# A change to a kernel

A Trainium2 kernel in raw Bass. Each change is traced through the code before it is run; then its result is given, and at the end why.

## The inputs

From the reference program:

~~~python
D_MODEL = 1024
BATCH = 1
SEQ = 512
DEPTH = 1
CHUNK = 64
Q_BLOCK = 128
MLA_HEADS = 8
MLA_NOPE = 64
MLA_ROPE = 32
MLA_QK = MLA_NOPE + MLA_ROPE
MLA_V = 64
Q_LORA = 256
KV_LORA = 128
ROPE_BASE = 10000.0
CA_HEADS = 8
CA_HEAD_DIM = 64
LEFT_CHUNKS = 8
BAND = (LEFT_CHUNKS + 1) * CHUNK
MAX_REL = 256
MLA_WIDTH = MLA_HEADS * MLA_V
CA_WIDTH = CA_HEADS * CA_HEAD_DIM
IN_WIDTHS = (Q_LORA, KV_LORA, MLA_ROPE, CA_WIDTH, CA_WIDTH, CA_WIDTH, D_MODEL, D_MODEL)
IN_WIDTH = Q_LORA + KV_LORA + MLA_ROPE + 3 * CA_WIDTH + 2 * D_MODEL
N_GROUPS = 4
EXPERTS_PER_GROUP = 8
N_EXPERTS = N_GROUPS * EXPERTS_PER_GROUP
TOP_K = 2
EXPERT_FF = 256
NORM_EPS = 1e-6
NEG_INF = -1e30
N_MOD = 6
D_MIX = 2 * D_MODEL
D_ATT = D_MIX // 2
ATT_HEAD_DIM = 64
ATT_HEADS = D_ATT // ATT_HEAD_DIM
ATT_STEPS = 128
DILATIONS = (1, 4, 16)
D_SSM = D_MIX - D_ATT
SSM_HEAD_DIM = 64
SSM_HEADS = D_SSM // SSM_HEAD_DIM
SSM_GROUPS = 2
SSM_STATE = 128
CONV_WIDTH = 4
CHUNK_2 = 128
NORM_EPS_2 = 1e-5
def setup_inputs(seed=0):
    out = dict(first_inputs(seed))
    for name, value in second_inputs(seed + 1).items():
        if name != "x":
            out[name + "_2"] = value
    return out
def setup_inputs(seed=0):
    import zlib
    import numpy as np
    out = dict(_drawn_inputs(seed))
    spreads = {}
    factors = {'g_mix': 3.245,
     'g_q': 8.0,
     'g_kv': 3.425,
     'b_re': 11.138,
     'conv_b_2': 3.549,
     'ln_b_2': 2.675,
     'b_rg': 5.2,
     'g_ffn': 2.872}
    for name, (base, spread) in spreads.items():
        noise = np.random.default_rng([zlib.crc32(name.encode()), seed]).standard_normal(out[name].shape)
        drawn = base * np.exp(spread * noise) if base else spread * noise
        out[name] = __import__('jax').numpy.asarray(drawn.astype(out[name].dtype))
    for name, factor in factors.items():
        out[name] = (out[name] * factor).astype(out[name].dtype)
    return out
~~~

## The kernel

This version passes the check below. Parts that the changes do not touch are left out, as marked.

~~~python
from contextlib import ExitStack
import numpy as np
import concourse.bass as bass
from concourse import mybir
F32 = mybir.dt.float32
F32R = mybir.dt.float32r
I32 = mybir.dt.int32
ALU = mybir.AluOpType
ACT = mybir.ActivationFunctionType
AX_X = mybir.AxisListType.X
P = 128
T = 512
TT = T // P
D = 1024
KT = D // P
RING = 8
HG = 8
EPS1, EPS2 = 1e-6, 1e-5
NEG = -1e30
MLA_SCALE = 96 ** -0.5
N_EXP, SLOTS = 32, 64
MAXPASS = T // SLOTS
MAX_QUADS = 12
ALPHA = 2.0 ** 0.25
SSM_H, SSM_P = 16, 64
N_PRE = 16 + 48 + 3 + 24 + 8
N_ADA = 48
PAIR_TILES = 12
N_POST = 8 * 3 + 12 + 8 + 8 + 16
V_NAMES = [("c", 8), ("b_ada", 48), ("g_mix", 8), ("g_ffn", 8), ("g_final", 8), ("g_q", 2), ("g_kv", 1),
# ... lines 31 to 36 left out
NV = _n
R_BR, R_DTB, R_ALOG, R_DSKIP, NR = 0, 36, 52, 68, 84
TWO_PI = 2 * np.pi
# ... lines 40 to 42 left out
ROUND = 12582912.0
def build(nc, xT_d, vec_d, rows_d, pos_d, rel_d, wr_d, wdt_d, pre_d, moe_d, post_d, out_d):
    ctx = ExitStack()
    with ctx:
        def sb(name, shape, dt=F32):
            return ctx.enter_context(nc.sbuf_tensor(name, shape, dt))
        def sem(name):
            return ctx.enter_context(nc.semaphore(name))
        def region(name, shape):
            with nc.sbuf_tensor(name, shape, F32) as f:
                pass
            return f, ctx.enter_context(nc.sbuf_tensor(name + "_r", shape, F32R))
        ring, ring_r = region("ring", [P, PAIR_TILES, D])
        RA = sb("RA", [P, KT, T])
        RB, RBr = region("RB", [P, KT, T])
        RC, RCr = region("RC", [P, KT, T])
        RD, RDr = region("RD", [P, KT, T])
        RE, REr = region("RE", [P, KT, T])
        RF, RFr = region("RF", [P, KT, T])
        RG, RGr = region("RG", [P, KT, T])
        RH, RHr = region("RH", [P, KT, T])
        SB = sb("SB", [P, 2, T])
        PB = sb("PB", [P, 2, T])
        PTB = sb("PTB", [P, 2, T])
        OTK = sb("OTK", [P, 2, T])
        SQ = sb("SQ", [P, 2, T])
        RINV = sb("RINV", [P, T])
        MASK = sb("MASK", [P, T])
        ident = sb("ident", [P, P])
# ... lines 72 to 83 left out
        ps = [ctx.enter_context(nc.psum_tensor(f"ps{i}", [P, T], F32)) for i in range(8)]
        ext_d = nc.dram_tensor("ext_scratch", [HG, 640], F32, kind="Internal").ap()
# ... lines 86 to 96 left out
        def slot_weight(b):
            return small[:, 144 + b:145 + b]
        def prod(m):
            return RF[:, 4 + m % 2 * 2:6 + m % 2 * 2, :].rearrange("p a b -> p (a b)")
        def ada_sum(m):
            return RH[:, 7, m % 2 * P:(m % 2 + 1) * P]
        def nmax(n):
            return small[:, 140 + n % 4:141 + n % 4]
        def zbuf(i):
            return (SB, PB)[i % 4 // 2][:, i % 2, :]
# ... lines 107 to 113 left out
        RCf = RC[:, :, :].rearrange("p a b -> p (a b)")
        REf = RE[:, :, :].rearrange("p a b -> p (a b)")
        RFf = RF[:, :, :].rearrange("p a b -> p (a b)")
        RDf = RD[:, :, :].rearrange("p a b -> p (a b)")
        RHf = RH[:, :, :].rearrange("p a b -> p (a b)")
        RGf = RG[:, :, :].rearrange("p a b -> p (a b)")
        h2tok = RCf.rearrange("p (t d) -> p t d", t=TT)
        posm = RFf[:, 0:(MAXPASS * N_EXP + 1) * TT]
        combr = RFf[:, 1040:1040 + N_EXP * TT]
        Zh, Zl = (RBr[:, 4 * i:4 * i + 4, :].rearrange("p (a b) c -> p a (b c)", a=2) for i in range(2))
        OH = REf[:, 0:1024].rearrange("p (a t s) -> p a t s", a=2, t=TT)
        OHW = REf[:, 1024:2048].rearrange("p (a t s) -> p a t s", a=2, t=TT)
        St = REr[:, 4:6, :]
        hid = REf[:, 3072:3584].rearrange("p (a f) -> p a f", a=2)
        hidT = REf[:, 3584:4096].rearrange("p (a f s) -> p a f s", a=2, f=2)
        Xg = RHf[:, 0:2048].rearrange("p (a k s) -> p a k s", a=2, k=KT)
        sg = RHf[:, 2048:2560].rearrange("p (a x) -> p a x", a=2)
        ranked = OTK[:, 1, 384:512].rearrange("p (a u) -> p a u", a=2)
# ... lines 132 to 182 left out
        acc = sem("acc")
        ev = [sem("ev0"), sem("ev1")]
# ... lines 185 to 204 left out
        list_ok = sem("list_ok")
        oh_ready = sem("oh_ready")
        ohw_ready = sem("ohw_ready")
        pool_w = sem("pool_w")
        got = sem("got")
        st_t = sem("st_t")
        x_ev = sem("x_ev")
        sg_done = sem("sg_done")
        hid_done = sem("hid_done")
        z_hi = sem("z_hi")
        z_ev = sem("z_ev")
        st_ev = sem("st_ev")
        y_full = sem("y_full")
        y_ev = sem("y_ev")
        x2_ok = sem("x2_ok")
        lnm_ok = sem("lnm_ok")
        dt_full = sem("dt_full")
        mod_ok = sem("mod_ok")
        rope_ok = sem("rope_ok")
        ang_ok = sem("ang_ok")
        pos_in = sem("pos_in")
        mask_mem = sem("mask_mem")
        lat_raw = sem("lat_raw")
        ropeb = sem("ropeb")
        zero_ok = sem("zero_ok")
        y0_ok = sem("y0_ok")
        ext_ok = sem("ext_ok")
        h2t_ok = sem("h2t_ok")
        sp1 = sem("sp1")
        sp2 = sem("sp2")
        xg_ok = sem("xg_ok")
        yd_full = sem("yd_full")
        yo_full = sem("yo_full")
        st_full = sem("st_full")
        mixp = sem("mixp")
        ba_base = sem("ba_base")
        bias_used = sem("bias_used")
        adt_ok = sem("adt_ok")
        conv_in = sem("conv_in")
        conv_ok = sem("conv_ok")
        xbc_ok = sem("xbc_ok")
        cs_full = sem("cs_full")
        cs_ok = sem("cs_ok")
        cb_full = sem("cb_full")
        cb_ok = sem("cb_ok")
        csb_full = sem("csb_full")
        dd_ok = sem("dd_ok")
        ee_ok = sem("ee_ok")
        mm_ok = sem("mm_ok")
        xgd_ok = sem("xgd_ok")
        yst_full = sem("yst_full")
        state_ok = sem("state_ok")
        y_tok = sem("y_tok")
        zt_ok = sem("zt_ok")
        mixn = sem("mixn")
        r_ok = sem("r_ok")
        mod_h = sem("mod_h")
        sel_ok = sem("sel_ok")
        flip_full = sem("flip_full")
        flip_ev = sem("flip_ev")
# ... lines 265 to 271 left out
        def V(name, i=0, n=1):
            return vec[:, V_AT[name] + i:V_AT[name] + i + n]
        def slot(n):
            return ring[:, n % RING, :]
        def part(m):
            return ring_r[:, RING + m % 2, :]
        def remainder(m):
            return ring_r[:, RING + 2 + m % 2, :]
        M_S1, M_G, M_O, M_Q2, M_XBC, M_Z, M_OUT = 0, 12, 36, 44, 60, 72, 88
        def arrival(m):
            if m < M_Q2:
                n = 16 + 3 * m if m < M_G else 67 + m - M_G
                return w_in[n % RING], 16 * (n // RING + 1), slot(n)
            n = m - M_Q2 if m < M_XBC else 24 + m - M_XBC
            return w_in2[(N_PRE + n) % RING], 16 * (n // RING + 1), slot(N_PRE + n)
        def used(m):
            for first, e in ((M_Z, PE_ZA), (M_XBC, PE_XBC), (M_Q2, PE_Q2), (M_O, PE_O)):
                if first <= m < M_OUT:
                    return acc, e + m - first + 1
            if m >= M_OUT:
                i = (m - M_OUT) // 2
                return (acc, PE_OUT + i + 1) if m % 2 else (half_used, i + 1)
            return (acc, PE_S1 + m + 1) if m < M_G else (g_used, m - M_G + 1)
        def ada_tile(m):
            return m if m < 16 else 17 + (m - 16) // 2 * 3 + (m - 16) % 2
        ADA_DVE = range(1, 16, 3)
        def product(m):
            if m in ADA_DVE:
                return prod_dve, m // 3 + 1
            return prod_ok, m + 1 - len([d for d in ADA_DVE if d < m])
        def freed_pre(n):
            if n < 16:
                return product(n)
            if n < 64:
                i, r = (n - 16) // 3, (n - 16) % 3
                if r:
                    return product(15 + 2 * i + r)
                return (w_split, i + 1) if i < 12 else (acc, PE_S1 + i + 1)
            if n < 67:
                return acc, PE_U + (4, 8, 16)[n - 64]
            return w_split, n - 67 + M_G + 1
        def freed_post(n):
            if 16 <= n < 24:
                return acc, PE_Q2 + n + 1
            return w_split, (n + M_Q2 if n < 16 else n - 24 + M_XBC) + 1
        def moe_slot(j):
            return (N_PRE + j) % RING if j < RING else j
        PE_S1 = 0
        PE_U = PE_S1 + 16
        PE_OT = PE_U + 16
        PE_O = PE_OT + 8
        PE_H = PE_O + 8
        PE_Q2 = PE_H + 8
        PE_OT2 = PE_Q2 + 24
        PE_XBC = PE_OT2 + 8
        PE_XT = PE_XBC + 12
        PE_BT = PE_XT + 8
        PE_YT = PE_BT + 2
        PE_ZA = PE_YT + 8
        PE_ZS = PE_ZA + 8
        PE_OUT = PE_ZS + 8
        assert all(e % 2 == 0 for e in (PE_U, PE_OT, PE_O, PE_H, PE_Q2, PE_OT2, PE_XBC, PE_XT, PE_BT, PE_YT, PE_ZA))
        def bank(e):
            return ps[6 + e % 2]
        def half(ap, h):
            return ap[(h % 2) * 64:(h % 2) * 64 + 64, h // 2, :]
        bias_hc = RG
        def group_ops(g):
            if g == 0:
                return (lambda h, t: half(qbT, h)[:, t * P:(t + 1) * P], lambda h, w: half(kbT, h)[:, 0:w],
                        lambda h, j: vb[:, j, h * 64:h * 64 + 64], lambda h: bias_hc[:, h, :])
            if g == 1:
                return (lambda h, t: RD[:, h, t * P:(t + 1) * P], lambda h, w: RE[:, h, 0:w],
                        lambda h, j: va[:, j, h * 64:h * 64 + 64], lambda h: MASK[:, :])
            o = (g - 2) * HG
            return (lambda h, t: half(RC, h + o)[:, t * P:(t + 1) * P], lambda h, w: half(RD, h + o)[:, 0:w],
                    lambda h, j: v2[:, j, (h + o) * 64:(h + o) * 64 + 64], lambda h: bias_hc[:, h, :])
        Z_SPLIT = ((), (0, 1), (2, 3, 4), (5, 6, 7))
        OT_DST = [obT, oaT, RB[:, 0:4, :], RB[:, 4:8, :]]
        ORDER = list(range(TT))
        UNITS = [(o, h) for o in range(TT) for h in range(HG)]
        NU = len(UNITS)
        def ot_event(g, o):
            return (PE_OT if g < 2 else PE_OT2) + (g % 2) * TT + o
        ST_H1, ST_Q, ST_KV, ST_H2 = 0, 8, 10, 11
        ST_F, ST_AT, ST_SS, ST_VAR = 19, 27, 35, 43
# ... lines 358 to 360 left out
        def _(sp):
# ... lines 362 to 374 left out
            for j in range(PAIR_TILES):
                if j < RING:
                    sp.wait_ge(*freed_pre(N_PRE + j - RING))
                elif j == RING:
                    sp.wait_ge(acc, PE_O + KT)
                sp.dma_start(ring[:, moe_slot(j), :], moe_d[bass.ds(at[j % 2] * 6 + j // 2, 1)].squeeze(0)).then_inc(
                    w_moe[j], 16)
            with sp.Fori(1, n_quads * 2) as p:
# ... lines 383 to 399 left out
        def _(pe):
            mm = nc.tensor.matmul
            e_state = [0]
            def free_bank(e):
                assert e == e_state[0], (e, e_state[0])
                e_state[0] += 1
                if e >= 2:
                    pe.wait_ge(ev[e % 2], e // 2)
            def arrive(n):
                pe.wait_ge(w_in[n % RING], 16 * (n // RING + 1))
            def arrive2(n):
                s = (N_PRE + n) % RING
                pe.wait_ge(w_in2[s], 16 * (n // RING + 1))
            def column(e, w, x, free=None):
                free_bank(e)
                k_n = free or KT
                for k in range(k_n):
                    last = mm(bank(e)[:, :], w[:, k * P:(k + 1) * P], x(k), start=(k == 0), stop=(k == k_n - 1))
                last.then_inc(acc, 1)
            def split_tile(out, m, x, first=True, last=True, ready=None, n_k=KT):
                xh, xl = x
                pe.wait_ge(w_split, m + 1)
                for k in range(n_k):
                    if ready:
                        pe.wait_ge(ready[0], ready[1] + k + 1)
                    w = slice(k * P, (k + 1) * P)
                    mm(out, part(m)[:, w], xh(k), start=first and k == 0, stop=False)
                    mm(out, part(m)[:, w], xl(k), start=False, stop=False)
                    ins = mm(out, remainder(m)[:, w], xh(k), start=False, stop=last and k == n_k - 1)
                return ins
            def split_column(e, m, x, ready=None):
                free_bank(e)
                split_tile(bank(e)[:, :], m, x, ready=ready).then_inc(acc, 1)
            def two(hi, lo):
                return (lambda k: hi[:, k, :]), (lambda k: lo[:, k, :])
            def column_tok(e, w, x):
                free_bank(e)
                for t in range(TT):
                    for k in range(KT):
                        last = mm(bank(e)[:, t * P:(t + 1) * P], x(k)[:, t * P:(t + 1) * P],
                                  w[:, k * P:(k + 1) * P], start=(k == 0), stop=(k == KT - 1))
                last.then_inc(acc, 1)
            def stats(at, n, b, ks=None):
                for k in ks or range(n):
                    pe.wait_ge(sq_ready, at + k + 1)
                    mm(ps[b][:, :], ones[:, :], SQ[:, (at + k) % 2, :], start=(k == 0),
                       stop=(k == n - 1)).then_inc(sq_used, 1)
            def ada(m, b, base):
                pe.wait_ge(red_ok, m + 1)
                mm(ps[b][:, m - base:m - base + 1], ada_sum(m), ones[:, 0:1], start=True, stop=True).then_inc(ada_done, 1)
            def hT(k):
                return RB[:, k, :]
            def attend(g):
                ql, kr, vv, _ = group_ops(g)
                def scores(u):
                    o, h = UNITS[u]
                    t = ORDER[o]
                    n = g * NU + u
                    if n >= 2:
                        pe.wait_ge(biased, n - 1)
                    w = (t + 1) * P
                    mm(ps[n % 2][:, 0:w], ql(h, t), kr(h, w), start=True, stop=True).then_inc(s_full, 1)
                def turn(u):
                    o, h = UNITS[u]
                    t = ORDER[o]
                    n = g * NU + u
                    pe.wait_ge(p_ready, n + 1)
                    if n >= 2:
                        pe.wait_ge(pt_ready[n % 2], n // 2)
                    for j in range(t + 1):
                        last = nc.tensor.transpose(ps[2 + n % 2][:, j * P:(j + 1) * P],
                                                   PB[:, n % 2, j * P:(j + 1) * P], ident[:, :])
                    last.then_inc(pt_full, 1)
                def values(u):
                    o, h = UNITS[u]
                    t = ORDER[o]
                    n = g * NU + u
                    i = g * TT + o
                    pe.wait_ge(pt_ready[n % 2], n // 2 + 1)
                    if h == 0 and i >= 2:
                        pe.wait_ge(o_ready, i - 1)
                    for j in range(t + 1):
                        last = mm(ps[4 + i % 2][:, h * 64:h * 64 + 64], PTB[:, n % 2, j * P:(j + 1) * P], vv(h, j),
                                  start=(j == 0), stop=(j == t))
                    last.then_inc(pv_done, 1)
                def outputs(o):
                    i = g * TT + o
                    e = ot_event(g, o)
                    free_bank(e)
                    pe.wait_ge(o_ready, i + 1)
                    for c in range(4):
                        last = nc.tensor.transpose(bank(e)[:, c * P:(c + 1) * P], OTK[:, i % 2, c * P:(c + 1) * P],
                                                   ident[:, :])
                    last.then_inc(acc, 1)
# ... lines 494 to 533 left out
            for t in range(TT):
                e = PE_U + 12 + t
                free_bank(e)
                mm(bank(e)[:, :], kvnT[:, t * P:(t + 1) * P], slot(n + 2)[:, 512:1024], start=True,
                   stop=True).then_inc(acc, 1)
            pe.wait_ge(ev[0], PE_OT // 2)
            pe.wait_ge(ev[1], PE_OT // 2)
# ... lines 541 to 583 left out
            for i in range(KT):
# ... lines 585 to 593 left out
                for c in range(4):
                    last = nc.tensor.transpose(bank(e)[:, c * P:(c + 1) * P], hT(hf * 4 + c)[:, t * P:(t + 1) * P],
                                               ident[:, :])
                last.then_inc(acc, 1)
            pe.wait_ge(mask_ok, 1)
            for t in range(TT):
# ... lines 600 to 617 left out
                    last = mm(ps[5][0:1, 64 + i * SLOTS:64 + (i + 1) * SLOTS], sel[:, 2 * i + hf:2 * i + hf + 1],
                              ranked[:, hf, :], start=(hf == 0), stop=(hf == 1))
            last.then_inc(list_full, 1)
            pe.wait_ge(ev[0], PE_Q2 // 2)
            pe.wait_ge(ev[1], PE_Q2 // 2)
            pe.wait_ge(route_ok, 1)
            pe.wait_ge(list_ok, 1)
            n_quads = pe.value_load(nqi[0:1, 0:1], min_val=1, max_val=MAX_QUADS)
            pe.sem_inc(got, 2)
            pe.sem_inc(st_t, 2)
            pe.sem_inc(y_full, 1)
            pe.sem_inc(ht_done, 2)
            pe.sem_inc(moe_used, 2 * PAIR_TILES)
            def gather(b, q2):
                pe.wait_ge(oh_ready, b + 1 + q2)
                pe.wait_ge(x_ev, b + 1 + q2)
                for k in range(KT):
                    for t in range(TT):
                        last = mm(ps[k // 4][:, (k % 4) * P:(k % 4 + 1) * P], h2tok[:, t, k * P:(k + 1) * P],
                                  OH[:, b % 2, t, :], start=(t == 0), stop=(t == TT - 1))
                last.then_inc(got, 1)
            gather(0, 0)
            with pe.Fori(0, n_quads) as q:
                def arrive_pair(b, j):
                    pe.wait_ge(w_moe[j], 16 * (1 + b) + q * 32)
                def gate_up(b):
                    pe.wait_ge(x_ev, b + 2 + q * 2)
                    pe.wait_ge(ht_ev, b + 1 + q * 2)
                    for s in range(4):
# ... lines 647 to 656 left out
                def down(b):
                    pe.wait_ge(hid_done, b + 1 + q * 2)
                    for f in range(2):
                        last = nc.tensor.transpose(ps[2 + b][:, f * P:(f + 1) * P], hid[:, b, f * P:(f + 1) * P],
                                                   ident[:, :])
                    pe.wait_ge(ohw_ready, b + 2 + q * 2)
                    mm(ps[2 + b][:, 256:257], OHW[:, b, 0, :], ones[:, 0:1], start=True, stop=True).then_inc(ht_done, 1)
                    pe.wait_ge(ht_ev, b + 3 + q * 2)
                    for j in range(8, 12):
                        arrive_pair(b, j)
                    for hf in range(2):
                        pe.wait_ge(z_ev, 2 * b + hf + 1 + q * 4)
                        for f in range(2):
                            for u in range(2):
# ... lines 671 to 677 left out
                def turn_slots(b):
                    pe.wait_ge(y_ev, b + 1 + q * KT)
                    for t in range(TT):
                        last = nc.tensor.transpose(ps[6 + b][:, t * P:(t + 1) * P], OH[:, b, t, :], ident[:, :])
                    last.then_inc(st_t, 1)
# ... lines 683 to 724 left out
            for i in range(8):
# ... lines 726 to 728 left out
                for c in range(4):
                    last = nc.tensor.transpose(bank(e)[:, c * P:(c + 1) * P],
                                               RG[:, hf * 4 + c, t * P:(t + 1) * P], ident[:, :])
                last.then_inc(acc, 1)
            pe.wait_ge(xbc_ok, 12)
            for g in range(2):
                e = PE_BT + g
                free_bank(e)
                for t in range(TT):
                    last = nc.tensor.transpose(bank(e)[:, t * P:(t + 1) * P], RF[:, g, t * P:(t + 1) * P], ident[:, :])
                last.then_inc(acc, 1)
            pe.wait_ge(adt_ok, 1)
            for c in range(TT):
# ... lines 742 to 791 left out
            def mix_stats(i):
                stats(*((ST_AT, KT, 2) if i < KT else (ST_SS, KT, 3)), ks=[i % KT])
# ... lines 794 to 799 left out
            def mean(k):
                pe.wait_ge(r_ok, k + 1)
                return mm(ps[4][:, :], ones[:, :], RA[:, k, :], start=(k == 0), stop=(k == KT - 1))
# ... lines 803 to 813 left out
        def tok_dst(view, t, hf):
            return view[:, t, hf * T:(hf + 1) * T]
        def quad(ap):
            return ap.rearrange("p (a b) -> p a b", a=4)
# ... lines 818 to 830 left out
        def u_dst(c):
            b = bank(PE_U + c)
            if c < 4:
                return [(RD[0:64, 2 * c, :], b[0:64, :]), (RD[64:128, 2 * c + 1, :], b[64:128, :])], MLA_SCALE
            if c < 8:
                return [((OTK if c % 2 == 0 else PTB)[:, (c - 4) // 2, :], b[:, :])], MLA_SCALE
            if c < 12:
                j = c - 8
                return [(RE[0:64, 2 * j, :], b[0:64, :]), (RE[64:128, 2 * j + 1, :], b[64:128, :])], 1.0
            return [(va[:, c - 12, :], b[:, :])], 1.0
        def q2_dst(i):
            b = bank(PE_Q2 + i)
            if i < 8:
                return [(RC[:, i, :], b[:, :])], 0.125
            if i < 16:
                return [(RD[:, i - 8, :], b[:, :])], 1.0
            return [(v2[:, :, (i - 16) * P:(i - 15) * P], quad(b[:, :]))], 1.0
        def ot_dst(g, o):
            t = ORDER[o]
            return [(OT_DST[g][:, :, t * P:(t + 1) * P], quad(bank(ot_event(g, o))[:, :]))], 1.0
        def multiply_ada(queue, engine, m):
            n = ada_tile(m)
            queue.wait_ge(w_in[n % RING], 16 * (n // RING + 1))
            if m >= 2:
                queue.wait_ge(red_ok, m - 1)
            engine.tensor_tensor(prod(m).rearrange("p (k n) -> p k n", k=KT),
                                 slot(n).rearrange("p (k n) -> p k n", k=KT),
                                 cact.unsqueeze(2).to_broadcast([P, KT, P]), ALU.mult).then_inc(product(m)[0], 1)
        @block.scalar
        def _(act):
            A = nc.scalar.activation
            links = [0]
            def link(ins):
                links[0] += 1
                ins.then_inc(act_c, 1)
                act.wait_ge(act_c, links[0])
            def evict(e, what):
                pairs, scale = what
                act.wait_ge(acc, e + 1)
                for dst, src in pairs:
                    ins = A(dst, src, ACT.Copy, scale=scale)
                ins.then_inc(ev[e % 2], 1)
            def norm(idx, at, n, b, src, ready, eps):
                for k in range(n):
                    ready(k)
                    if at + k >= 2:
                        act.wait_ge(sq_used, at + k - 1)
                    A(SQ[:, (at + k) % 2, :], src(k), ACT.Square).then_inc(sq_ready, 1)
                root(idx, at, n, b, eps)
            def root(idx, at, n, b, eps):
                act.wait_ge(sq_used, at + n)
                if idx > 0:
                    act.wait_ge(rinv_used, idx)
                link(A(RINV[:, :], ps[b][:, :], ACT.Ln, scale=1.0 / (n * P), bias=eps))
                A(RINV[:, :], RINV[:, :], ACT.Exp, scale=-0.5).then_inc(rinv_ok, 1)
            def hi(m):
                s, count, tile = arrival(m)
                act.wait_ge(s, count)
                if m >= 2:
                    act.wait_ge(*used(m - 2))
                A(part(m), tile, ACT.Copy).then_inc(w_hi, 1)
            def attend(g):
                def evict_pt(u):
                    n = g * NU + u
                    if n % 2 == 0:
                        return
                    w = (ORDER[UNITS[u][0]] + 1) * P
                    act.wait_ge(pt_full, n + 1)
                    if n >= 2:
                        act.wait_ge(pv_done, n - 1)
                    A(PTB[:, 1, 0:w], ps[3][:, 0:w], ACT.Copy).then_inc(pt_ready[1], 1)
                for u in range(NU):
                    o, h = UNITS[u]
# ... lines 904 to 933 left out
            act.wait_ge(ext_out, 16)
            act.dma_start(RG[:, :, :], bass.AP(ext_d.tensor, 0, [[1, P], [640, HG], [1, T]])).then_inc(bias_in, 16)
            hi(0)
            hi(1)
            for k in range(KT + 1):
# ... lines 939 to 941 left out
                if k:
                    act.wait_ge(h_ok, k)
                    A(RDr[:, k - 1, :], RB[:, k - 1, :], ACT.Copy).then_inc(x_hi, 1)
            for i in range(16):
                if i + 2 < M_G:
# ... lines 947 to 971 left out
            for k in range(KT):
                A(REr[:, k, :], RH[:, k, :], ACT.Copy).then_inc(oab_hi, 1)
            for i in range(KT):
                if i >= 2:
# ... lines 976 to 984 left out
            def x1_ready(k):
                if k + 2 < KT:
                    hi(M_O + k + 2)
                act.wait_ge(x1_ok, k + 1)
            norm(3, ST_H2, KT, 2, lambda k: RA[:, k, :], x1_ready, eps1)
            for k in range(KT):
                act.wait_ge(mod_h, KT + k + 1)
                A(RB[:, k, :], RB[:, k, :], ACT.Identity, bias=mod[:, 24 + k:25 + k]).then_inc(h_ok, 1)
            for i in range(8):
                if i % 2:
                    e = PE_H + i
                    evict(e, ([(tok_dst(h2tok, i // 2, 1), bank(e)[:, :])], 1.0))
            act.wait_ge(sp1, 1)
            A(SB[:, 0, 32:52], SB[:, 0, 0:20], ACT.Exp).then_inc(sp2, 1)
            act.wait_ge(list_ok, 1)
            n_quads = act.value_load(nqi[0:1, 0:1], min_val=1, max_val=MAX_QUADS)
            act.sem_inc(x_ev, 1)
            act.sem_inc(z_ev, 2)
            act.sem_inc(ht_ev, 2)
            def gathered(b, q2, q24):
                act.wait_ge(got, b + 3 + q2)
                act.wait_ge(moe_used, PAIR_TILES * b + 8 + q24)
                A(Xg[:, b % 2, 0:4, :], quad(ps[0][:, :]), ACT.Copy)
                A(Xg[:, b % 2, 4:8, :], quad(ps[1][:, :]), ACT.Copy).then_inc(x_ev, 1)
            gathered(0, 0, 0)
            with act.Fori(0, n_quads) as q:
                def gate(b):
                    act.wait_ge(moe_used, PAIR_TILES * (b + 2) + 8 + q * (2 * PAIR_TILES))
                    A(sg[:, b, :], ps[2 + b][:, 0:256], ACT.Silu).then_inc(sg_done, 1)
                def turned_hidden(b):
                    act.wait_ge(ht_done, b + 3 + q * 2)
                    act.wait_ge(moe_used, PAIR_TILES * b + 12 + q * (2 * PAIR_TILES))
                    A(hidT[:, b, :, :], ps[2 + b][:, 0:256].rearrange("p (f s) -> p f s", f=2),
                      ACT.Copy)
                    A(slot_weight(b), ps[2 + b][:, 256:257], ACT.Copy).then_inc(ht_ev, 1)
                    act.wait_ge(ht_ev, b + 3 + q * 2)
                def downs(b):
                    act.wait_ge(y_full, 1 + q * KT)
                    act.wait_ge(dn_half, b + 1 + q * 2)
                    A(Zh[:, b, 0:T], ps[4][:, :], ACT.Copy, scale=slot_weight(b)).then_inc(z_hi, 1)
                    act.wait_ge(moe_used, PAIR_TILES * (b + 3) + q * (2 * PAIR_TILES))
                    A(Zh[:, b, T:D], ps[5][:, :], ACT.Copy, scale=slot_weight(b)).then_inc(z_hi, 1)
                def turned(b):
                    act.wait_ge(st_t, 3 + b + q * 2)
                    A(St[:, b, :], ps[6 + b][:, :], ACT.Copy).then_inc(st_ev, 1)
                gate(0)
                gathered(1, q * 2, q * (2 * PAIR_TILES))
                turned(0)
                turned(1)
                turned_hidden(0)
                downs(0)
                gate(1)
                gathered(2, q * 2, q * (2 * PAIR_TILES))
                turned_hidden(1)
                downs(1)
            hi(M_Q2)
            hi(M_Q2 + 1)
            norm(4, ST_F, KT, 2, lambda k: RA[:, k, :], lambda k: act.wait_ge(x1_ok, KT + k + 1), eps1)
            for k in range(KT):
                act.wait_ge(x2_ok, k + 1)
                A(RBr[:, k, :], RA[:, k, :], ACT.Copy).then_inc(x_hi, 1)
            for i in range(24):
                if i < 14:
# ... lines 1048 to 1055 left out
            for k in range(KT):
                A(RCr[:, k, :], RA[:, k, :], ACT.Copy).then_inc(x_hi, 1)
            act.wait_ge(pv_done, 4 * NU)
            for i in range(13):
                if i < 12:
                    hi(M_XBC + i + 2)
                    if i >= 2:
                        act.wait_ge(conv_ok, i - 1)
                    act.wait_ge(acc, PE_XBC + i + 1)
                    ins = A(convbuf[i % 2][:, 3:T + 3], bank(PE_XBC + i)[:, :], ACT.Copy)
                    ins.then_inc(ev[i % 2], 1)
# ... lines 1067 to 1083 left out
            for c in range(TT):
# ... lines 1085 to 1087 left out
                for k in Z_SPLIT[c]:
                    act.wait_ge(skip_ok, TT)
                    A(RCr[:, k, :], RA[:, k, :], ACT.Copy).then_inc(x_hi, 1)
            for i in range(8):
                if i % 2:
                    e = PE_YT + i
                    evict(e, ([(RH[:, 4:8, (i // 2) * P:(i // 2 + 1) * P], quad(bank(e)[:, :]))], 1.0))
            def mix_parts(dst, src, first):
                for k in range(KT):
                    act.wait_ge(mixn, first + k + 1)
                    A(dst[:, k, :], src[:, k, :], ACT.Copy).then_inc(x_hi, 1)
            for i in range(16):
                e = PE_ZA + i
                hi(M_Z + i + 2)
                if i >= 4:
                    act.wait_ge(mixp, i - 3)
                act.wait_ge(acc, e + 1)
                A(zbuf(i), bank(e)[:, :], ACT.Silu).then_inc(ev[e % 2], 1)
                if i == 12:
                    root(5, ST_AT, KT, 2, eps2)
# ... lines 1108 to 1115 left out
        def _(dve):
            v = nc.vector
            links = [0]
            def link(ins):
                links[0] += 1
                ins.then_inc(dve_c, 1)
                dve.wait_ge(dve_c, links[0])
            def evict(e, what):
                pairs, scale = what
                dve.wait_ge(acc, e + 1)
                for dst, src in pairs:
                    ins = v.tensor_scalar(dst, src, scale, None, ALU.mult) if scale != 1.0 else v.tensor_copy(dst, src)
                ins.then_inc(ev[e % 2], 1)
            def lo(m):
                dve.wait_ge(w_hi, m + 1)
                v.tensor_tensor(remainder(m), arrival(m)[2], part(m).bitcast(F32), ALU.subtract).then_inc(w_split, 1)
            def reduce_ada(m):
                dve.wait_ge(*product(m))
                if m >= 2:
                    dve.wait_ge(ada_done, m - 1)
                v.tensor_reduce(ada_sum(m), prod(m).rearrange("p (k n) -> p n k", k=KT), AX_X, ALU.add).then_inc(red_ok, 1)
            def attend(g):
                def evict_pt(u):
                    n = g * NU + u
                    if n % 2:
                        return
                    w = (ORDER[UNITS[u][0]] + 1) * P
                    dve.wait_ge(pt_full, n + 1)
                    if n >= 2:
                        dve.wait_ge(pv_done, n - 1)
                    v.tensor_copy(PTB[:, 0, 0:w], ps[2][:, 0:w]).then_inc(pt_ready[0], 1)
                def normalise(o):
                    i = g * TT + o
                    dve.wait_ge(pv_done, HG * (i + 1))
                    r = rsinv[:, 0:HG]
                    link(v.reciprocal(r, rowsum[:, (i % 2) * HG:(i % 2) * HG + HG]))
                    if i >= 2:
                        gg, tt = (i - 2) // TT, (i - 2) % TT
                        dve.wait_ge(acc, ot_event(gg, tt) + 1)
                    v.tensor_tensor(OTK[:, i % 2, :].rearrange("p (h c) -> p h c", h=HG),
                                    ps[4 + i % 2][:, :].rearrange("p (h c) -> p h c", h=HG),
                                    r.unsqueeze(2).to_broadcast([P, HG, 64]), ALU.mult).then_inc(o_ready, 1)
# ... lines 1158 to 1216 left out
            for k in range(KT):
                dve.wait_ge(x_hi, k + 1)
                v.tensor_tensor(REr[:, k, :], RB[:, k, :], RDr[:, k, :].bitcast(F32), ALU.subtract).then_inc(h_lo, 1)
            lo(1)
            for i in range(16):
# ... lines 1222 to 1249 left out
            link(v.tensor_scalar(sinT, sinT, V("sign"), None, ALU.mult))
            dve.wait_ge(acc, PE_S1 + M_G)
            link(v.tensor_tensor(SB[0:32, 0, :], krT[0:32, :], cosT[0:32, :], ALU.mult))
            link(v.tensor_tensor(SB[0:32, 1, :], krT[32:64, :], sinT[32:64, :], ALU.mult))
# ... lines 1254 to 1280 left out
            for k in range(KT):
                dve.wait_ge(oab_hi, k + 1)
                if k == 0:
                    dve.wait_ge(pv_done, 2 * NU)
                v.tensor_tensor(RFr[:, k, :], RH[:, k, :], REr[:, k, :].bitcast(F32), ALU.subtract).then_inc(oab_lo, 1)
            for i in range(KT):
                b = 4 * ((i + 1) % 2)
# ... lines 1288 to 1297 left out
                v.tensor_tensor(RHr[:, i, :], SB[:, i % 2, :], RDr[:, i, :].bitcast(F32),
                                ALU.subtract).then_inc(g_done, 1)
            for i in range(KT):
                e = PE_O + i
                if i + 2 < KT:
                    lo(M_O + i + 2)
                dve.wait_ge(acc, e + 1)
                v.scalar_tensor_tensor(RA[:, i, :], bank(e)[:, :], gt1h[:, i:i + 1], RA[:, i, :], ALU.mult,
                                       ALU.add).then_inc(x1_ok, 1)
# ... lines 1307 to 1315 left out
            def lane(a, n):
                return SB[:, 0, a:a + n]
            L = OTK[:, 1, 0:144].rearrange("p (t n) -> p t n", t=TT)
            dve.wait_ge(lg_raw, 1)
            v.tensor_copy(PTB[0:36, 0, :], ps[0][0:36, :]).then_inc(lg_sb, 1)
            dve.wait_ge(lg_full, 1)
            link(v.tensor_tensor(L, ps[1][:, 0:144].rearrange("p (t n) -> p t n", t=TT),
                                 rows[:, 0:36].unsqueeze(1).to_broadcast([P, TT, 36]), ALU.add))
            for i in range(8):
                if i % 2 == 0:
                    e = PE_H + i
                    evict(e, ([(tok_dst(h2tok, i // 2, 0), bank(e)[:, :])], 1.0))
            R = SB[:, 1, :]
            def r3(a, n):
                return R[:, a:a + TT * n].rearrange("p (t n) -> p t n", t=TT)
            def first_max(src, n, top, oh):
                link(v.tensor_reduce(top, src, AX_X, ALU.max))
                c = r3(256, n)
                link(v.tensor_tensor(c, src, top.unsqueeze(2).to_broadcast([P, TT, n]), ALU.is_equal))
                link(v.scalar_tensor_tensor(c, c, -64.0, iota64[:, 0:n].unsqueeze(1).to_broadcast([P, TT, n]),
                                            ALU.mult, ALU.add))
                link(v.tensor_reduce(R[:, 384:388], c, AX_X, ALU.min))
                link(v.tensor_tensor(oh, c, R[:, 384:388].unsqueeze(2).to_broadcast([P, TT, n]), ALU.is_equal))
# ... lines 1339 to 1352 left out
            link(v.tensor_tensor(lane(0, 16).rearrange("p (t n) -> p t n", t=TT), L[:, :, 0:4],
                                 gmax.unsqueeze(2).to_broadcast([P, TT, 4]), ALU.subtract))
            v.tensor_tensor(lane(16, 4), top2, top1, ALU.subtract).then_inc(sp1, 1)
            link(v.tensor_tensor(chosen, oh1, oh2, ALU.add))
            dve.sem_inc(mask_ok, 1)
# ... lines 1358 to 1367 left out
            def et(ap, p=0):
                return ap[:, p * P:(p + 1) * P].rearrange("p (e t) -> p t e", t=TT)
# ... lines 1370 to 1397 left out
            def one_hot(b, q2):
                dve.wait_ge(st_t, b + 1 + q2)
                if b:
                    dve.wait_ge(ohw_ready, b + q2)
                for u in range(2):
                    at = units[0:1, 0, bass.ds(q2 * 2 + 2 * b + u, 1)] if b else units[0:1, 0, u:u + 1]
                    block_no = dve.value_load(at, min_val=0, max_val=MAXPASS * N_EXP)
                    ins = v.tensor_tensor(OH[:, b % 2, :, u * SLOTS:(u + 1) * SLOTS],
                                          iota64[:, :].unsqueeze(1).to_broadcast([P, TT, SLOTS]),
                                          posm[:, bass.ds(block_no * TT, TT)].unsqueeze(2).to_broadcast([P, TT, SLOTS]),
                                          ALU.is_equal)
                ins.then_inc(oh_ready, 1)
            one_hot(0, 0)
            with dve.Fori(0, n_quads) as q:
                def hidden(b):
                    dve.wait_ge(sg_done, b + 1 + q * 2)
                    dve.wait_ge(ht_done, b + 1 + q * 2)
                    v.tensor_tensor(hid[:, b, :], sg[:, b, :], ps[2 + b][:, 256:512], ALU.mult).then_inc(hid_done, 1)
                def downs_rest(b):
                    for hf in range(2):
                        dve.wait_ge(z_hi, 2 * b + hf + 1 + q * 4)
                        half_d = slice(hf * T, (hf + 1) * T)
                        v.scalar_tensor_tensor(Zl[:, b, half_d], ps[4 + hf][:, :], slot_weight(b),
                                               Zh[:, b, half_d].bitcast(F32), ALU.mult, ALU.subtract).then_inc(z_ev, 1)
                one_hot(1, q * 2)
                hidden(0)
# ... lines 1424 to 1507 left out
            def heads(ap, o=0, n=8):
                return ap[:, o:o + n].unsqueeze(2).to_broadcast([P, n, 64])
            def h8(ap):
                return ap.rearrange("p (h c) -> p h c", h=8)
# ... lines 1512 to 1554 left out
            def mix_square(i):
                at = ST_AT + i
                dve.wait_ge(mixp, i + 1)
                dve.wait_ge(sq_used, at - 1)
                tile = RB[:, i, :] if i < KT else RH[:, i - KT, :]
                v.tensor_tensor(SQ[:, at % 2, :], tile, tile, ALU.mult).then_inc(sq_ready, 1)
            def mix_norm(idx, reg, gain):
                dve.wait_ge(rinv_ok, idx)
                for k in range(KT):
                    v.scalar_tensor_tensor(reg[:, k, :], reg[:, k, :], V(gain, k), RINV[:, :], ALU.mult,
                                           ALU.mult).then_inc(mixn, 1)
                dve.wait_ge(mixn, KT * (idx - 5))
                dve.sem_inc(rinv_used, 1)
# ... lines 1568 to 1575 left out
            for i in range(KT):
                e = PE_OUT + i
                if i + 1 < KT:
                    lo(M_OUT + 2 * i + 2)
                    lo(M_OUT + 2 * i + 3)
                dve.wait_ge(acc, e + 1)
                v.scalar_tensor_tensor(RA[:, i, :], RA[:, i, :], ALPHA, bank(e)[:, :], ALU.mult,
                                       ALU.add).then_inc(r_ok, 1)
# ... lines 1584 to 1595 left out
        def _(pool):
            g = nc.gpsimd
            links = [0]
            def link(ins):
                links[0] += 1
                ins.then_inc(pool_c, 1)
                pool.wait_ge(pool_c, links[0])
# ... lines 1603 to 1632 left out
            pool.wait_ge(prod_ok, N_ADA - len(ADA_DVE))
            pool.wait_ge(acc, PE_S1 + M_G)
            g.memset(RD[96:128, 0:8:2, :], 0.0)
            g.memset(RD[0:32, 1:8:2, :], 0.0)
# ... lines 1637 to 1643 left out
            for k in range(KT):
                link(g.tensor_copy(RGr[:, k, :], RB[:, k, :]))
                g.tensor_tensor(RCr[:, k, :], RB[:, k, :], RGr[:, k, :].bitcast(F32), ALU.subtract).then_inc(x_lo, 1)
            pool.wait_ge(acc, PE_O + KT)
            link(g.memset(RD[:, :, :], 0.0))
            pool.sem_inc(y0_ok, 1)
            pool.wait_ge(route_ok, 1)
            pool.wait_ge(list_ok, 1)
            n_quads = pool.value_load(nqi[0:1, 0:1], min_val=1, max_val=MAX_QUADS)
            pool.sem_inc(ohw_ready, 1)
            with pool.Fori(0, n_quads) as q:
                for b in range(2):
                    pool.wait_ge(ht_done, b + 1 + q * 2)
# ... lines 1657 to 1670 left out
            def remainders(dst, hi_r, src, first, ks):
                for k in ks:
                    pool.wait_ge(x_hi, first + k + 1)
                    g.tensor_tensor(dst[:, k, :], src[:, k, :], hi_r[:, k, :].bitcast(F32), ALU.subtract).then_inc(x_lo, 1)
            remainders(RFr, RBr, RA, 8, range(KT))
            g.iota(delta, [[-1, T]], base=T - P, channel_multiplier=1, allow_small_or_imprecise_dtypes=True)
# ... lines 1677 to 1718 left out
def _tiles(w):
    m = w.shape[1] // P
    return w.reshape(KT, P, m, P).transpose(2, 1, 0, 3).reshape(m, P, D)
def _cols(v):
    return v.reshape(-1, P).T
def kernel(**inputs):
# ... lines 1725 to 1761 left out
    parts = {"c": _cols(a["c"][0]), "b_ada": _cols(a["b_ada"][0]), "g_mix": _cols(a["g_mix"][0]),
# ... lines 1763 to 1767 left out
             "inv": np.tile(inv, 8)[:, None], "sign": np.tile(np.repeat(np.float32([-1, 1]), 16), 4)[:, None]}
# ... lines 1769 to 1775 left out
    for name in arrays:
        arrays[name] = np.ascontiguousarray(arrays[name])
        args.append(nc.dram_tensor(f"in_{name}", arrays[name].shape, mybir.dt.from_np(arrays[name].dtype),
                                   kind="ExternalInput").ap())
    args.append(nc.dram_tensor("outT", (D, T), F32, kind="ExternalOutput").ap())
# ... lines 1781 to 1784 left out
~~~

## The check

Each version is built for the chip and then run in the instruction-level simulator with its race detector on. The run must end, and the outputs must be finite and agree with the reference within bounds. A version can fail by a data race, a semaphore race, a deadlock, NaN or inf, wrong values, a read of memory that it has not written, or a refusal by the build. The simulator fills memory that was never written with NaN and refuses most reads of bytes that still belong to an earlier tile.

## Change 1, to the kernel above

~~~diff
--- before.py
+++ after.py
@@ -117,11 +117,14 @@
         RDf = RD[:, :, :].rearrange("p a b -> p (a b)")
         RHf = RH[:, :, :].rearrange("p a b -> p (a b)")
         RGf = RG[:, :, :].rearrange("p a b -> p (a b)")
-        h2tok = RCf.rearrange("p (t d) -> p t d", t=TT)
+        h2_hi, h2_lo = (r.rearrange("p (t a) c -> p t (a c)", t=TT) for r in (RCr, RGr))
+        h2_raw = RGf.rearrange("p (t d) -> p t d", t=TT)
         posm = RFf[:, 0:(MAXPASS * N_EXP + 1) * TT]
         combr = RFf[:, 1040:1040 + N_EXP * TT]
         Zh, Zl = (RBr[:, 4 * i:4 * i + 4, :].rearrange("p (a b) c -> p a (b c)", a=2) for i in range(2))
         OH = REf[:, 0:1024].rearrange("p (a t s) -> p a t s", a=2, t=TT)
+        OHr = REr[:, 0:2, :].rearrange("p a (t s) -> p a t s", t=TT)
+        Xs = RFf[:, 2048:4096].rearrange("p (a d) -> p a d", a=2)
         OHW = REf[:, 1024:2048].rearrange("p (a t s) -> p a t s", a=2, t=TT)
         St = REr[:, 4:6, :]
         hid = REf[:, 3072:3584].rearrange("p (a f) -> p a f", a=2)
@@ -208,6 +211,8 @@
         pool_w = sem("pool_w")
         got = sem("got")
         st_t = sem("st_t")
+        xs_ev = sem("xs_ev")
+        xt_done = sem("xt_done")
         x_ev = sem("x_ev")
         sg_done = sem("sg_done")
         hid_done = sem("hid_done")
@@ -223,9 +228,6 @@
         rope_ok = sem("rope_ok")
         ang_ok = sem("ang_ok")
         pos_in = sem("pos_in")
-        mask_mem = sem("mask_mem")
-        lat_raw = sem("lat_raw")
-        ropeb = sem("ropeb")
         zero_ok = sem("zero_ok")
         y0_ok = sem("y0_ok")
         ext_ok = sem("ext_ok")
@@ -237,10 +239,7 @@
         yo_full = sem("yo_full")
         st_full = sem("st_full")
         mixp = sem("mixp")
-        ba_base = sem("ba_base")
-        bias_used = sem("bias_used")
         adt_ok = sem("adt_ok")
-        conv_in = sem("conv_in")
         conv_ok = sem("conv_ok")
         xbc_ok = sem("xbc_ok")
         cs_full = sem("cs_full")
@@ -252,10 +251,8 @@
         ee_ok = sem("ee_ok")
         mm_ok = sem("mm_ok")
         xgd_ok = sem("xgd_ok")
-        yst_full = sem("yst_full")
         state_ok = sem("state_ok")
         y_tok = sem("y_tok")
-        zt_ok = sem("zt_ok")
         mixn = sem("mixn")
         r_ok = sem("r_ok")
         mod_h = sem("mod_h")
@@ -621,6 +618,7 @@
             pe.wait_ge(ev[0], PE_Q2 // 2)
             pe.wait_ge(ev[1], PE_Q2 // 2)
             pe.wait_ge(route_ok, 1)
+            pe.wait_ge(h2t_ok, KT)
             pe.wait_ge(list_ok, 1)
             n_quads = pe.value_load(nqi[0:1, 0:1], min_val=1, max_val=MAX_QUADS)
             pe.sem_inc(got, 2)
@@ -631,12 +629,20 @@
             def gather(b, q2):
                 pe.wait_ge(oh_ready, b + 1 + q2)
                 pe.wait_ge(x_ev, b + 1 + q2)
+                for hf in range(2):
+                    for t in range(TT):
+                        for h2 in (h2_hi, h2_lo):
+                            last = mm(ps[hf][:, :], OHr[:, b % 2, t, :], h2[:, t, hf * T:(hf + 1) * T],
+                                      start=(t == 0 and h2 is h2_hi), stop=(t == TT - 1 and h2 is h2_lo))
+                last.then_inc(got, 1)
+            def turn_gathered(b, q2):
+                pe.wait_ge(xs_ev, b + 1 + q2)
                 for k in range(KT):
-                    for t in range(TT):
-                        last = mm(ps[k // 4][:, (k % 4) * P:(k % 4 + 1) * P], h2tok[:, t, k * P:(k + 1) * P],
-                                  OH[:, b % 2, t, :], start=(t == 0), stop=(t == TT - 1))
-                last.then_inc(got, 1)
+                    last = nc.tensor.transpose(ps[k // 4][:, (k % 4) * P:(k % 4 + 1) * P],
+                                               Xs[:, b % 2, k * P:(k + 1) * P], ident[:, :])
+                last.then_inc(xt_done, 1)
             gather(0, 0)
+            turn_gathered(0, 0)
             with pe.Fori(0, n_quads) as q:
                 def arrive_pair(b, j):
                     pe.wait_ge(w_moe[j], 16 * (1 + b) + q * 32)
@@ -661,6 +667,7 @@
                                                    ident[:, :])
                     pe.wait_ge(ohw_ready, b + 2 + q * 2)
                     mm(ps[2 + b][:, 256:257], OHW[:, b, 0, :], ones[:, 0:1], start=True, stop=True).then_inc(ht_done, 1)
+                    turn_gathered(b + 1, q * 2)
                     pe.wait_ge(ht_ev, b + 3 + q * 2)
                     for j in range(8, 12):
                         arrive_pair(b, j)
@@ -990,10 +997,11 @@
             for k in range(KT):
                 act.wait_ge(mod_h, KT + k + 1)
                 A(RB[:, k, :], RB[:, k, :], ACT.Identity, bias=mod[:, 24 + k:25 + k]).then_inc(h_ok, 1)
-            for i in range(8):
-                if i % 2:
-                    e = PE_H + i
-                    evict(e, ([(tok_dst(h2tok, i // 2, 1), bank(e)[:, :])], 1.0))
+            for i in range(1, KT, 2):
+                e = PE_H + i
+                act.wait_ge(acc, e + 1)
+                A(h2_hi[:, i // 2, T:D], bank(e)[:, :], ACT.Copy)
+                A(h2_raw[:, i // 2, T:D], bank(e)[:, :], ACT.Copy).then_inc(ev[1], 1)
             act.wait_ge(sp1, 1)
             A(SB[:, 0, 32:52], SB[:, 0, 0:20], ACT.Exp).then_inc(sp2, 1)
             act.wait_ge(list_ok, 1)
@@ -1001,12 +1009,18 @@
             act.sem_inc(x_ev, 1)
             act.sem_inc(z_ev, 2)
             act.sem_inc(ht_ev, 2)
-            def gathered(b, q2, q24):
+            def gathered(b, q2):
                 act.wait_ge(got, b + 3 + q2)
+                for hf in range(2):
+                    ins = A(Xs[:, b % 2, hf * T:(hf + 1) * T], ps[hf][:, :], ACT.Copy)
+                ins.then_inc(xs_ev, 1)
+            def turned_gathered(b, q2, q24):
+                act.wait_ge(xt_done, b + 1 + q2)
                 act.wait_ge(moe_used, PAIR_TILES * b + 8 + q24)
                 A(Xg[:, b % 2, 0:4, :], quad(ps[0][:, :]), ACT.Copy)
                 A(Xg[:, b % 2, 4:8, :], quad(ps[1][:, :]), ACT.Copy).then_inc(x_ev, 1)
-            gathered(0, 0, 0)
+            gathered(0, 0)
+            turned_gathered(0, 0, 0)
             with act.Fori(0, n_quads) as q:
                 def gate(b):
                     act.wait_ge(moe_used, PAIR_TILES * (b + 2) + 8 + q * (2 * PAIR_TILES))
@@ -1028,14 +1042,16 @@
                     act.wait_ge(st_t, 3 + b + q * 2)
                     A(St[:, b, :], ps[6 + b][:, :], ACT.Copy).then_inc(st_ev, 1)
                 gate(0)
-                gathered(1, q * 2, q * (2 * PAIR_TILES))
+                gathered(1, q * 2)
                 turned(0)
                 turned(1)
                 turned_hidden(0)
+                turned_gathered(1, q * 2, q * (2 * PAIR_TILES))
                 downs(0)
                 gate(1)
-                gathered(2, q * 2, q * (2 * PAIR_TILES))
+                gathered(2, q * 2)
                 turned_hidden(1)
+                turned_gathered(2, q * 2, q * (2 * PAIR_TILES))
                 downs(1)
             hi(M_Q2)
             hi(M_Q2 + 1)
@@ -1324,7 +1340,7 @@
             for i in range(8):
                 if i % 2 == 0:
                     e = PE_H + i
-                    evict(e, ([(tok_dst(h2tok, i // 2, 0), bank(e)[:, :])], 1.0))
+                    evict(e, ([(h2_hi[:, i // 2, 0:T], bank(e)[:, :]), (h2_raw[:, i // 2, 0:T], bank(e)[:, :])], 1.0))
             R = SB[:, 1, :]
             def r3(a, n):
                 return R[:, a:a + TT * n].rearrange("p (t n) -> p t n", t=TT)
@@ -1402,7 +1418,7 @@
                 for u in range(2):
                     at = units[0:1, 0, bass.ds(q2 * 2 + 2 * b + u, 1)] if b else units[0:1, 0, u:u + 1]
                     block_no = dve.value_load(at, min_val=0, max_val=MAXPASS * N_EXP)
-                    ins = v.tensor_tensor(OH[:, b % 2, :, u * SLOTS:(u + 1) * SLOTS],
+                    ins = v.tensor_tensor(OHr[:, b % 2, :, u * SLOTS:(u + 1) * SLOTS],
                                           iota64[:, :].unsqueeze(1).to_broadcast([P, TT, SLOTS]),
                                           posm[:, bass.ds(block_no * TT, TT)].unsqueeze(2).to_broadcast([P, TT, SLOTS]),
                                           ALU.is_equal)
@@ -1647,6 +1663,11 @@
             pool.wait_ge(acc, PE_O + KT)
             link(g.memset(RD[:, :, :], 0.0))
             pool.sem_inc(y0_ok, 1)
+            for i in range(KT):
+                pool.wait_ge(ev[i % 2], (PE_H + i) // 2 + 1)
+                at = slice(i % 2 * T, i % 2 * T + T)
+                g.tensor_tensor(h2_lo[:, i // 2, at], h2_raw[:, i // 2, at], h2_hi[:, i // 2, at].bitcast(F32),
+                                ALU.subtract).then_inc(h2t_ok, 1)
             pool.wait_ge(route_ok, 1)
             pool.wait_ge(list_ok, 1)
             n_quads = pool.value_load(nqi[0:1, 0:1], min_val=1, max_val=MAX_QUADS)
~~~

### Trace

1. Hunks in order.
 - Views: `h2_hi` over `RCr`, `h2_lo` over `RGr` and `h2_raw` over `RGf` replace `h2tok`. `OHr` lies over `REr[:, 0:2]`, and `Xs` over `RFf[:, 2048:4096]`.
 - Semaphores: `xs_ev` and `xt_done` are added and eight names are removed.
 - PE: a wait `h2t_ok` >= 8 is added. `gather` now makes [slot, feature] rows in ps[0] and ps[1] with hi/lo passes. `turn_gathered` transposes `Xs` into the same banks, once before the loop and once inside `down`.
 - ACT: odd H evictions write `h2_hi` and `h2_raw`. `gathered` splits into `gathered` and `turned_gathered`.
 - DVE: even H evictions write both views, and `one_hot` writes `OHr`.
 - Pool: eight subtractions into `h2_lo`, each incrementing `h2t_ok`.

2. Shapes.
 - `RCr` is [128, 8, 512]. With t=4 the rearrange gives a=2 and [128, 4, 1024], so token tile t holds features 0..511 in row 2t and 512..1023 in row 2t+1.
 - `h2_raw` uses the same flat offsets t*1024+d over RG, so `h2_lo[:, i // 2, at]` is element for element the bytes of `h2_raw[:, i // 2, at]`.
 - `OHr` maps (a, t, s) to a*512+t*128+s, exactly `OH`. The F32 transposes in `turn_slots` therefore still see the one-hot values.
 - `Xs` is [128, 2, 1024] at 2048..4095. `posm` ends at 1028 and `combr` at 1168, so neither overlaps `Xs`.
 - No new allocation is made, so no space sum is needed.

3. Operand legality.
 - The matmul has stationary `OHr[:, b % 2, t, :]` (128 columns) and moving `h2[:, t, hf * T:...]` (512 columns), both F32R, into one 2 KiB bank. The output is 512 fp32, which the Trainium skill's PSUM page allows.
 - All three F32R views are written under F32R before use: `h2_hi` by ACT and DVE, `h2_lo` by Pool, `OHr` by DVE.
 - Pool touches only SBUF in its subtraction. No operand breaks a stated rule.

4. Accumulation. For hf=0 the first matmul (t=0, `h2_hi`) has start and the eighth (t=3, `h2_lo`) has stop. hf=1 is in ps[1], so the two groups do not share a bank. Each sum is one-hot times (hi + lo). The remainder restores what rounding to F32R dropped, so the gathered row is finite and close to the fp32 value.

5. H evictions and the `ev` count.
 - PE_H = 16+16+8+8 = 48. Event 48+i increments `ev[i % 2]` and brings it to (48+i)//2+1.
 - Pool waits for that number: i=0 gives 25 on ev[0], i=1 gives 25 on ev[1], i=7 gives 28 on ev[1].
 - Could a different increment meet it? Event e needs `acc` e+1, and PE issued e only after `ev[e % 2]` >= e//2, so increments on one parity are chained. Each wait is met by its own event.
 - On each engine the second copy carries the increment. ACT and DVE queues are strict FIFO. A queue order alone would not prove completion, but `evict` and the old `gathered` use the same last-instruction increment, and engine updates fire at completion of the later copy of an in-order pipeline.

6. In-place subtraction. Pool reads `h2_raw` and `h2_hi` after `ev`, then writes `h2_lo` on the same offsets of one instruction. PE waits `pe.wait_ge(h2t_ok, KT)`, which is 8 after eight increments, before any gather. No printed line otherwise increments `h2t_ok`.

7. Is RG free when `h2_raw` is written?
 - The earlier printed content is Pool's `RGr` high part of RB, with `RCr` its low part. Pool's read precedes `x_lo`, which feeds PE work issued before PE_O.
 - The evictions wait `acc` >= 49, so those matmuls have completed, because matmuls end in program order.
 - Names defined in the left-out lines may lie over `RGf`; that cannot be read here.

8. Is RG reused too early after the loop? Pool leaves its loop early, but `remainders(RFr, RBr, RA, 8, ...)` waits `x_hi` >= 9. ACT gives that only after its own loop, the norm over `x1_ok` and `x2_ok`. Those follow DVE's last y accumulation and so PE's last gather. RF (`Xs`) is protected by the same wait.

9. Loop prologue.
 - PE seeds got=2; ACT seeds x_ev=1.
 - `gather(0,0)` needs oh_ready 1 and x_ev 1, then got=3. `gathered(0,0)` waits 3 and sets xs_ev=1.
 - `turn_gathered(0,0)` waits 1, so ps[0] and ps[1] have been read before the transposes overwrite them. Then xt_done=1, `turned_gathered(0,0,0)` waits 1 and moe_used 8 (seeded 24), and x_ev=2.

10. Trip q=0.
 - `gate_up(0)` needs x_ev 2, which is met. `gather(1,0)` needs oh_ready 2 and x_ev 2, then got=4. ACT sets xs_ev=2.
 - In `down(0)`, after `ht_done`, `turn_gathered(1,0)` waits 2 and gives xt_done=2. ACT `turned_hidden(0)` needs only `ht_done`, issued before it; then `turned_gathered(1)` waits 2 and sets x_ev=3.
 - `gate_up(1)` needs 3. `gather(2,0)` needs x_ev 3, then got=5, xs_ev=3, xt_done=3, x_ev=4.
 - Trip q=3 shifts each by 6: `gate_up(0)` needs 8, and x_ev is 2+6=8. The last trip does the same one-ahead gather as before.

11. Could the PE call order, left out, deadlock this?
 - The old ACT ran `gathered(1)` and `turned(0/1)` before `turned_hidden(0)`, which `down(0)` awaits. So `gather(1)` and both `turn_slots` precede `down(0)`, and `xs_ev` is reachable.
 - The danger is `gate_up(1)` standing before `down(0)`. The counts speak against it: `gate(b)` waits 12(b+2)+8+24q, so 44 for b=1, which is 24 + all 12 of pair 0 + 8. That is the order gate_up(0), down(0), gate_up(1).
 - Nothing printed contradicts this.

12. Buffers in the loop.
 - `Xs[:,1]` is rewritten by `gathered(1)` only after ACT waited the previous `xt_done` for that half, and `Xs[:,0]` likewise.
 - Xg half 1 is guarded by moe_used 20+24q, the end of pair 2q-1's gate_up. Half 0 is guarded by 32+24q.
 - For ps[0] and ps[1], `gather` waits the `x_ev` of the preceding transposed read. The y outputs appear to alternate ps[6] and ps[7], since `turn_slots` waits `y_ev` b+1+8q, which fits bank 6+b.

13. Removed semaphores. The eight names have no use in printed lines. A use in left-out lines cannot be excluded, but no printed wait loses its partner.

14. Weighing. No fault follows from printed lines. The riskiest access is the new RG traffic, closed before the gather by `pe.wait_ge(h2t_ok, KT)` and after the loop by Pool's `x_hi` wait. Next is `turn_gathered` inside `down`, closed by `pe.wait_ge(xs_ev, b + 1 + q2)`. What remains is hidden aliases of RG and RF, and the hidden call order. The forecast is a pass.

Verdict before the run: it passes the check (chance of passing: 82 in 100).

### Result

The version read memory that it had not written, or went out of bounds.

~~~text
RuntimeError: Attempt to read data for sbuf tensor RE (id: 15) accessed memory that's potentially conflicting with
  - RE_r (line 54, 
~~~

## Trying a fix

The message, cut after "(line 54, ", reports a read through tensor RE, id 15, of bytes held by RE_r. Line 54 is `region`'s return line, which allocates the `_r` tensor over the released F32 one. The change makes `one_hot` write `OHr`, a view of `REr`, while `OH` still names the same bytes through `REf`. Both cover elements 0 to 1023, so RE_r owns them after `oh_ready`. `turn_slots` then reads `OH[:, b, t, :]` through RE; the left-out Pool loop lines likely read `OH` too, for `OHW`. A repair can give the F32 readers the owning tensor. Changing the definition of `OH` covers every reader, where a patch to `turn_slots` would miss left-out ones. The RC, RG and `Xs` printed reads already use the name last written.

~~~diff
--- before.py
+++ after.py
@@ -123,5 +123,5 @@
         combr = RFf[:, 1040:1040 + N_EXP * TT]
         Zh, Zl = (RBr[:, 4 * i:4 * i + 4, :].rearrange("p (a b) c -> p a (b c)", a=2) for i in range(2))
-        OH = REf[:, 0:1024].rearrange("p (a t s) -> p a t s", a=2, t=TT)
+        OH = REr[:, 0:2, :].rearrange("p a b -> p (a b)").bitcast(F32).rearrange("p (a t s) -> p a t s", a=2, t=TT)
         OHr = REr[:, 0:2, :].rearrange("p a (t s) -> p a t s", t=TT)
         Xs = RFf[:, 2048:4096].rearrange("p (a d) -> p a d", a=2)
~~~

Every read through `OH` now goes to RE_r, the tensor `one_hot` writes, with the same offsets and still typed F32, so the transposes keep their dtype and `ident`. No count and no space changes. The kernel already uses `bitcast(F32)` on F32R slices; here a rearrange follows it, a small build risk. A second fault in the left-out RG or RF users, hidden by this early stop, is the larger risk. A pass is likely. Chance of passing: 83 in 100.

The patched version passed the check.

The run confirms that the refusal came from reads through `OH` and that one line is enough; it does not show which instruction read first, and the patched version was not run on a chip. The patch only quiets the check: addresses, dtype and order stay as they were. It gives up no overlap and no part of the change. The left-out readers of `OH` are a guess, marked as likely.

## Why change 1 failed

The deciding rule comes from the check's statement and the message: most reads of bytes must go through the tensor that last wrote them. Before the change `one_hot` wrote and `turn_slots` read through the same view `OH`, so the reader had the writer's name. `gather` also read `OH`, and the change moved that reader along with the writer, but not the other readers of `OH`.

On a chip the two views are the same address. `turn_slots` has no wait on `oh_ready` of its own, and its place among the PE calls is in left-out lines; the patched version keeps that order and passed with the race detector on. By the code only the checker objects; not run on a chip.

The trace in hindsight. Step 2 stopped short: "`OHr` maps (a, t, s) to a*512+t*128+s, exactly `OH`. The F32 transposes in `turn_slots` therefore still see the one-hot values." It proved equal addresses and assumed that was enough for every read through `OH`. The printed code hinted otherwise: reads of F32R data as F32 go through the writer's name, as in `part(m).bitcast(F32)`, `RDr[:, k, :].bitcast(F32)` and the new `h2_hi[:, i // 2, at].bitcast(F32)`. The printed read through `OH` lacked that.

Step 3 checked only the new F32R operands for a writer under their name, and not the old F32 reader whose writer had moved. Step 5 says queue order alone does not prove completion, and rests the earlier of two copies on the completion of the later one in an in-order pipeline and on the old code's habit. The patched version keeps those two-copy increments, so they did not fail the check. Step 10 says that `turned_hidden(0)` "needs only `ht_done`"; it also waits for `moe_used` >= 12 + 24q, which the seed of 24 meets at q=0 and the previous trip's increments meet later. Step 14 looked for the risk in RG and in `turn_gathered`, and never returned to `OH`.

To carry over. When a change moves a write to the other tensor name of an aliased pair, list every reader of those bytes that runs after that write and before the next one, and check that each reads through the new writer's name, by `bitcast` if the dtype differs. For most reads, equal offsets do not satisfy this checker.
